# A change to a kernel

A Trainium2 kernel in Tile. Each change is traced through the code before it is run; then its result is given, and at the end why.

## The inputs

From the reference program:

~~~python
D_MODEL = 2048
BATCH = 1
SEQ = 256
DEPTH = 1
HEAD_DIM = 128
ATTN_GROUPS = ((128, 1), (512, 4), (2048, 16))
N_GROUPS = 3
ATTN_HEADS_PER_GROUP = 8
ATTN_QKV_WIDTH = N_GROUPS * ATTN_HEADS_PER_GROUP * HEAD_DIM
ATTN_OUT_WIDTH = ATTN_HEADS_PER_GROUP * HEAD_DIM
HGRN_HEADS = 8
HGRN_KEY_DIM = 128
HGRN_VAL_DIM = 128
HGRN_WIDTH = HGRN_HEADS * HGRN_KEY_DIM
HGRN_CHUNK = 64
ROPE_THETA = 10000.0
NORM_EPS = 1e-6
D_FF = -(-8 * D_MODEL // (3 * 256)) * 256
IN_COLS = 3 * ATTN_QKV_WIDTH + 4 * HGRN_WIDTH + 2 * D_MODEL
kernel_name = "hybrid_dilated_attn_hgrn2_gated_block"
_drawn_inputs = setup_inputs
def setup_inputs(seed: int = 0) -> dict:
    key = jax.random.key(seed)
    ks = jax.random.split(key, 16)
    f32 = jnp.float32
    def w(k, shape, fan_in):
        return jax.random.normal(k, shape, f32) * (fan_in ** -0.5)
    def gain(k, shape):
        return 1.0 + 0.02 * jax.random.normal(k, shape, f32)
    return {
        "x": jax.random.normal(ks[0], (BATCH, SEQ, D_MODEL), f32),
        "w_in": w(ks[1], (DEPTH, D_MODEL, IN_COLS), D_MODEL),
        "w_attn_branch": w(ks[2], (DEPTH, ATTN_OUT_WIDTH, D_MODEL), ATTN_OUT_WIDTH),
        "w_hgrn_branch": w(ks[3], (DEPTH, HGRN_HEADS * HGRN_VAL_DIM, D_MODEL), HGRN_HEADS * HGRN_VAL_DIM),
        "w_mix_out": w(ks[4], (DEPTH, D_MODEL, D_MODEL), D_MODEL),
        "hgrn_lower_bounds": 0.1 * jax.random.normal(ks[5], (DEPTH + 1, HGRN_WIDTH), f32),
        "hgrn_norm_gain": gain(ks[6], (DEPTH, HGRN_HEADS * HGRN_VAL_DIM)),
        "norm_mix_pre": gain(ks[7], (DEPTH, D_MODEL)),
        "norm_mix_post": gain(ks[8], (DEPTH, D_MODEL)),
        "w_ffn_gate_up": w(ks[9], (DEPTH, D_MODEL, 2 * D_FF), D_MODEL),
        "w_ffn_down": w(ks[10], (DEPTH, D_FF, D_MODEL), D_FF),
        "norm_ffn_pre": gain(ks[11], (DEPTH, D_MODEL)),
        "norm_ffn_post": gain(ks[12], (DEPTH, D_MODEL)),
    }
def setup_inputs(seed=0):
    import zlib
    import numpy as np
    out = dict(_drawn_inputs(seed))
    spreads = {}
    factors = {'hgrn_lower_bounds': 5.505,
     'hgrn_norm_gain': 3.56,
     'norm_mix_post': 3.467,
     'norm_ffn_pre': 3.494,
     'norm_ffn_post': 5.042}
    for name, (base, spread) in spreads.items():
        noise = np.random.default_rng([zlib.crc32(name.encode()), seed]).standard_normal(out[name].shape)
        drawn = base * np.exp(spread * noise) if base else spread * noise
        out[name] = __import__('jax').numpy.asarray(drawn.astype(out[name].dtype))
    for name, factor in factors.items():
        out[name] = (out[name] * factor).astype(out[name].dtype)
    return out
~~~

## The kernel

This version passes the check below. Parts that the changes do not touch are left out, as marked.

~~~python
from collections import deque
from contextlib import ExitStack
import numpy as np
import concourse.bacc as bacc
import concourse.bass as bass
import concourse.tile as tile
from concourse import mybir
from concourse._compat import with_exitstack
from concourse.bass_utils import run_bass_kernel_spmd
from concourse.masks import make_identity
F32 = mybir.dt.float32
F32R = mybir.dt.float32r
I32 = mybir.dt.int32
AF = mybir.ActivationFunctionType
OP = mybir.AluOpType
P = 128
S = 256
D = 2048
KD = D // P
FF = 5632
KF = FF // P
HD = 128
HW = 1024
EPS = 1e-6
QSCALE = HD ** -0.5
LEVELS = (1, 2, 4, 8, 16, 32)
COL_Q, COL_K, COL_V = 0, 3072, 6144
COL_QR, COL_FR, COL_IR, COL_GR = 9216, 10240, 11264, 12288
COL_GA, COL_GB = 13312, 15360
X7, H7 = tuple(range(5)), tuple(range(5))
MIX = [[(3, 0), (4, 0), (5, 0), (0, 1), (6, 0), (1, 1), (2, 0), (7, 0)],
       [(3, 0), (4, 0), (0, 1), (5, 0), (1, 1), (2, 0), (6, 0), (7, 0)]]
def order(steps):
    k = steps.count("7")
    return [(steps[:i].count(x) + k * (x == "8"), int(x == "7")) for i, x in enumerate(steps)]
EARLY = [order(x) for x in ["88878878", "87878787"] + ["87877877"] * 6 + ["88787787", "88787878"]]
FFN = [order(x) for x in ["88878787"] + ["87877877", "87877877", "87877877", "87877877", "87877877", "87877877", "87877877", "87877877", "87877877"]]
DOWN = [[((n + 16 * j) % 22, n in by7) for n in range(KF // 2)] for j, by7 in enumerate( ([4, 6, 8, 10, 12, 14, 16, 18], [0, 2, 4, 6, 8, 10, 12, 14, 16, 18]))]
TURN = 1
PAIRS = ((0, 0), (0, 1)), ((1, 0), (1, 1)), ("p1", "p6"), ("p5", "p7")
N_RAW, N_SPLIT, AHEAD, WARM, BRIDGE, LATER = 3, 3, 2, 8, 6, 16
BY_HAND = (2, 2)
N_F = 13
BESIDE, LAG = (2, 3, 4, 5, 6, 7), 22
WIDE_FQ, FLIP = 2, 1
KEPT_P, KEPT, KEPT_H = (18,), (6, 10), (16,)
READY, PACE, READY_IN, READY_TWICE = {(2, 1), (2, 3), (3, 1), (3, 3), (4, 1), (4, 3), (5, 1), (5, 3), (6, 1), (6, 3), (7, 1), (7, 3), (8, 1), (8, 3), (9, 1), (9, 3), (10, 1), (10, 3), (11, 6), (11, 10), (11, 14), (12, 4), (12, 8), (12, 12), (12, 16)}, (4, 6), ((-5, 0), (2, 110)), ((2, 64),)
class Block:
    def __init__(self, kind, w, nk, col, xs, evac, pre=None, mid=None, post=None):
        self.kind, self.w, self.nk, self.col = kind, w, nk, col
        self.xs, self.evac = xs, evac
        self.pre, self.mid, self.post = pre, mid, post
        self.per = 4 if kind == "W" else 2
        self.width = 1024 // self.per
        self.steps = nk // self.per
        self.banks, self.at, self.side = None, {}, None
class Wide:
    def __init__(self, w, cols, order, xs, seven, evac, prep=None, pre=None, post=None, turn=None):
        self.w, self.cols, self.order, self.xs, self.seven = w, cols, order, xs, seven
        self.evac, self.prep, self.pre, self.post, self.turn = evac, prep, pre, post, turn
        self.last7 = max((i for i, (m, s) in enumerate(order) if s), default=None)
        self.steps = len(order)
        self.bank, self.open, self.rest, self.flip, self.at = {}, set(), None, False, {}
        self.whole = True
class Step:
    def __init__(self, block, i, unit, half):
        self.block, self.i, self.unit, self.half = block, i, unit, half
        self.raw = self.parts = None
        self.home = self.rest = self.between = self.ready = self.sums = None
        self.last = i == block.steps - 1
@with_exitstack
def tile_hybrid_block(ctx: ExitStack, tc: tile.TileContext, t, out):
    nc = tc.nc
    PSUM = bass.MemoryType.PSUM
    cpool = ctx.enter_context(tc.tile_pool(name="cpool", bufs=1, reuse_waits="tile"))
    stream = ctx.enter_context(tc.tile_pool(name="stream", bufs=1, reuse_waits="tile"))
    rpool = ctx.enter_context(tc.tile_pool(name="rpool", bufs=1, reuse_waits="tile"))
    hpool = ctx.enter_context(tc.tile_pool(name="hpool", bufs=1, reuse_waits="tile"))
    dram = ctx.enter_context(tc.tile_pool(name="dram", bufs=1, space=bass.MemoryType.DRAM))
    ctx.enter_context(tc.manual_schedule())
    serial = [0]
    def nm(s):
        serial[0] += 1
        return f"{s}_{serial[0]}"
    def rslot(s):
        return rpool.tile([P, 1024], F32R, tag="r", bufs=16, name=nm(s))
    def hslot(s):
        return hpool.tile([P, 2, 512], F32, tag="h", bufs=4, name=nm(s))
    psum = {n: ctx.enter_context(ExitStack()) for n in ("acc", "aux")}
    banks_of = {}
    def banks(n, by):
        if banks_of.get(n, (None, None))[0] != by:
            psum[n].close()
            p = tc.tile_pool(
                name=nm(n), bufs=4 // by, space=PSUM, reuse_waits="tile",
                side="left" if n == "acc" else "right",
            )
            banks_of[n] = by, psum[n].enter_context(p)
        return banks_of[n][1]
    def bank_of(n):
        return banks(n, 1).tile([P, 512], F32, tag=n, name=nm(n))
    def pair_of(n):
        return banks(n, 2).tile([P, 2, 512], F32, tag=n, name=nm(n))
    def aux():
        return bank_of("aux")
    def acc_bank():
        return bank_of("acc")
    def p3(s, dtype, n, bufs, tag=None):
        return pool["now"].tile([P, n], dtype, tag=tag or s, bufs=bufs, name=nm(s))
    def four_e():
        return p3("e", F32, 2048, 1).rearrange("p (n c) -> p n c", n=4)
    def small(s, n=8, bufs=6):
        return cpool.tile([P, n], F32, tag=f"small{n}", bufs=bufs, name=nm(s))
    def mm(ps, lhsT, rhs, start, stop):
        nc.tensor.matmul(ps, lhsT, rhs, start=start, stop=stop, skip_group_check=True)
    def rsqrt_mean(dst, ss, n, bias=None):
        w = ss.shape[-1]
        v, y, a = (small(s)[:, :w] for s in ("v", "y", "a"))
        bias = bias or (eps[:, 0:1], eps[:, 1:2])
        nc.scalar.activation(y, ss, AF.Ln, scale=1.0 / n, bias=bias[0])
        nc.scalar.activation(y, y, AF.Exp, scale=-0.5)
        nc.vector.tensor_scalar(v, ss, -0.5 / n, bias[1], op0=OP.mult, op1=OP.add)
        if w == 1:
            nc.vector.scalar_tensor_tensor(out=a, in0=y, scalar=v, in1=y, op0=OP.mult, op1=OP.mult)
        else:
            nc.vector.tensor_mul(a, y, y)
            nc.vector.tensor_mul(a, a, v)
        nc.vector.scalar_tensor_tensor(
            out=dst, in0=a, scalar=1.5, in1=y, op0=OP.add, op1=OP.mult
        )
    stage = ctx.enter_context(ExitStack())
    pool = {}
    def enter(name):
        if name == "late":
            stage.pop_all().close()
        elif pool:
            pool["stack"].close()
        pool["stack"] = stage.enter_context(ExitStack())
        pool["now"] = pool["stack"].enter_context(
            tc.tile_pool(name=name, bufs=1, reuse_waits="tile")
        )
        pool["name"] = name
    kp = stage.enter_context(tc.tile_pool(name="kp", bufs=1, reuse_waits="tile"))
    enter("early")
    warm = kp.tile([P, 512], mybir.dt.bfloat16, name="warm")
    nc.vector.memset(warm, 0.0)
    ones = cpool.tile([P, P], F32R, name="ones")
    ident = cpool.tile([P, P], F32, name="ident")
    make_identity(nc, ident)
    nc.gpsimd.tensor_scalar(ones, ident, 0.0, 1.0, op0=OP.mult, op1=OP.add)
    eps = cpool.tile([P, 2], F32, name="eps")
    nc.gpsimd.memset(eps[:, 0:1], EPS)
    nc.gpsimd.memset(eps[:, 1:2], -0.5 * EPS)
    rowg = pool["now"].tile([48, P], F32, name="rowg")
    nc.scalar.dma_start(rowg[0:16], t["norm_mix_pre"][0].rearrange("(a p) -> a p", p=P))
    nc.scalar.preload_act_table_set("natural_log_exp_and_others")
    colg = cpool.tile([P, 56], F32, name="colg")
    r1c = cpool.tile([P, 2], F32, name="r1c")
    rzc = cpool.tile([P, 2], F32, name="rzc")
    r2c = cpool.tile([P, 2], F32, name="r2c")
    r3c = cpool.tile([P, 2], F32, name="r3c")
    def fslot(s):
        return pool["now"].tile([P, 1024], F32, tag="f", bufs=N_F, name=nm(s))
    def kslot(s):
        return kp.tile([P, 1024], F32, tag="qk", bufs=3, name=nm(s))
    def ptile(s):
        n = {"early": 4, "middle": 5, "late": 2}[pool["name"]]
        return pool["now"].tile([P, 512], F32, tag="p", bufs=n, name=nm(s))
    rowb = kp.tile([P, S], F32, name="rowb")
    cs = kp.tile([P, 2, S], F32, name="cs")
    gainr = kp.tile([P, HW], F32, name="gainr")
    tabs = kp.tile([P, 4, S], F32, name="tabs")
    bounds = kp.tile([P, 64], F32, name="bounds")
    lb, lb1 = bounds[:, :8], bounds[:, 8:16]
    masks = {}
    blocks, seq, units, extra = [], [], [], []
    def add(*args, **kw):
        b = Block(*args, **kw)
        b.unit0 = len(units)
        blocks.append(b)
        for c in range(b.steps):
            if c % 2 == 0:
                units.append([])
            seq.append(Step(b, c, len(units) - 1, c % 2))
            units[-1].append(seq[-1])
    def add_seven(*args, flip, whole=True, stage=None, **kw):
        b = Wide(*args, **kw)
        b.flip, b.whole, b.unit0, b.stage = flip, whole, len(units), stage
        b.plus = stage == "ffn"
        blocks.append(b)
        for i in range(b.steps):
            seq.append(Step(b, i, len(units), 0))
            units.append([seq[-1]])
    def add_wide(w, nk, col, xs, ev):
        for i in range(2):
            add("W", w, nk, col + 256 * i, xs, both_halves(ev, i))
    def both_halves(ev, i):
        def go(banks):
            s = ptile("sum").rearrange("p (h t) -> p h t", h=2)
            for n, ps in enumerate(banks):
                nc.scalar.activation(s[:, n, :], ps[:, S:], AF.Copy)
            for n, ps in enumerate(banks):
                nc.vector.tensor_add(s[:, n, :], ps[:, :S], s[:, n, :])
            yield from ev(i, s)
        return go
    def parts(st):
        return (slice(0, 512), slice(512, 1024)) if st is seq[0] else (slice(0, 1024),)
    def load(u, half):
        if u >= len(units) or half >= len(units[u]):
# ... lines 210 to 216 left out
        if type(b) is Wide:
            m, by7 = b.order[i]
            for g, col in enumerate(b.cols):
                src = b.w[2 * m * P : (2 * m + 2) * P, col : col + 512]
                nc.sync.dma_start(
# ... lines 222 to 224 left out
                if g == 0 and by7:
                    rows = b.w[(2 * m + 1) * P : (2 * m + 2) * P, col : col + 512]
                    nc.gpsimd.dma_start(raw[:, :512], rows, accum_op=OP.add)
            return
        st.raw = st.raw[:, half * 1024 : (half + 1) * 1024]
        rows = b.per * P
        src = b.w[i * rows : (i + 1) * rows, b.col : b.col + b.width]
        src = src.rearrange("(k p) c -> p k c", p=P)
        dst = st.raw.rearrange("p (k c) -> p k c", k=b.per)
# ... lines 234 to 237 left out
    def raw_slot(u):
        if any(u in x for x in extra):
            return p3("raw", F32, 2048, 1)
        return stream.tile([P, 2048], F32, tag="raw", bufs=N_RAW, name=nm("raw"))
# ... lines 242 to 250 left out
        for half in (0, 1) if len(units[u]) == 1 else (st.half,):
# ... lines 252 to 254 left out
    def wslot():
        return stream.tile([P, 2048], F32R, tag="w", bufs=N_SPLIT, name=nm("w"))
    def sums_home():
        return [p3(x, F32R, 1536, 1)[:, :1024] for x in ("dh", "dl")]
    def wlow():
        return p3("wl", F32R, 2048, 3)
# ... lines 261 to 264 left out
        raw = st.raw
# ... lines 266 to 301 left out
        b, raw = st.block, st.raw
# ... lines 303 to 329 left out
    def split_sums(st, flat, prep):
        hi, lo = (p3(x, F32R, 1536, 1) for x in ("dh", "dl"))
        nc.scalar.activation(hi, flat, AF.Copy)
        yield
        next(prep, None)
        nc.vector.tensor_sub(lo, flat, hi.bitcast(F32))
        st.parts += hi, lo
        later = [x for x in seq[st.n + 1 :] if type(x.block) is Wide and x.block.order[x.i][1]]
        if len(later) > 1 and later[1].ready is not None:
            get_ready(later[1])
    def get_ready(st):
        st.sums = sums_slot(st)
        nc.sync.dma_start(st.sums, st.ready)
    def sums_slot(st):
        n = [x for x in seq if x.block.__class__ is Wide and x.block.stage and x.block.order[x.i][1]]
        if len(H7) < 5 or st not in n:
            return p3("sum", F32, 1536, 1)
        return p3(("sum", "sum2")[n.index(st) % 2], F32, 1536, 1)
    def sums_before(steps):
        def one(st):
# ... lines 350 to 354 left out
            st.ready = dram.tile([P, 1536], F32, name=nm("ready"))
# ... lines 356 to 371 left out
    def multiply_wide(st, sides=(0, 1), groups=(0, 1)):
        b, i = st.block, st.i
        m, by7 = b.order[i]
        def prod(key, x, w, j, last=False):
            if key not in b.bank:
                side = "aux" if b.flip == (type(key) is not tuple) else "acc"
# ... lines 378 to 389 left out
        def act_of(s, k):
            return [x[:, s * P : (s + 1) * P] for x in b.xs(2 * m + k)[:2]]
# ... lines 392 to 437 left out
        b.rest = e
    def add_up(b):
        for keys in PAIRS[:2]:
            if b.whole:
                e = b.rest[:, 2 * keys[0][0] : 2 * keys[0][0] + 2]
                nc.vector.tensor_add(e, b.bank[keys], e)
                continue
            for s, g in keys:
                e = b.rest[:, 2 * s + g]
                nc.vector.tensor_add(e, b.bank[s, g], e)
    def seven_sums(f, dst):
        s = ptile("s").rearrange("p (n t) -> p n t", n=4)
        x = f.rearrange("p k (s t) -> p (k s) t", s=2)
        nc.vector.tensor_sub(s[:, :2, :], x[:, 0:4:3, :], x[:, 1:2, :].to_broadcast([P, 2, P]))
        nc.vector.tensor_add(s[:, 2, :], s[:, 1, :], x[:, 0, :])
        nc.vector.tensor_sub(s[:, 3, :], x[:, 2, :], s[:, 2, :])
        yield
        nc.scalar.activation(dst[:, 0], s, AF.Copy)
        yield
        nc.vector.tensor_sub(dst[:, 1], s, dst[:, 0].bitcast(F32))
    def pair_sums(x, which, store, slot):
        for m in which:
            f = ptile("f").rearrange("p (k t) -> p k t", k=2)
            xs = x.slots[m]
            nc.vector.tensor_add(f, xs[:, :, 0, :].bitcast(F32), xs[:, :, 1, :].bitcast(F32))
            dst = slot().rearrange("p (z n t) -> p z n t", z=2, n=4)
            yield from seven_sums(f, dst)
            store[m] = sums_of(dst)
            yield
    def sums_of(dst):
        return lambda n: (dst[:, 0, n, :], dst[:, 1, n, :])
    class Split:
        def __init__(self, s, nk, slot=rslot):
            self.flat, self.slots, self.there = [], [], set()
            for _ in range(nk // 2 if slot else 0):
                self.grow(slot(s))
        def grow(self, x):
            self.flat.append(x)
            self.slots.append(x.rearrange("p (k z t) -> p k z t", k=2, z=2))
        def __call__(self, k):
            x = self.slots[k // 2]
            both = self.flat[k // 2][:, k % 2 * 512 : k % 2 * 512 + 512]
            return x[:, k % 2, 0, :], x[:, k % 2, 1, :], both
        def f32(self, k):
            return self(k)[0].bitcast(F32)
        def put(self, n, src, timed=False):
            self.high(n, src, timed)
            self.low(n, src, timed)
        def high(self, n, src, timed=False):
            hi = self.slots[n][:, :, 0, :]
            if timed:
                hi, src = by_side(hi), in_time(src)
            nc.scalar.activation(hi, src, AF.Copy)
        def low(self, n, src, timed=False):
            hi, lo = (self.slots[n][:, :, z, :] for z in range(2))
            if timed:
                hi, lo, src = by_side(hi), by_side(lo), in_time(src)
            nc.vector.tensor_sub(lo, src, hi.bitcast(F32))
            self.there.add(n)
        def after(self, q):
            def x(k):
                while k // 2 not in self.there:
                    advance(q)
                return self(k)
            return x
        def turned(self, src, n0, n):
            for i in range(n):
                ps = aux()
                for kk in range(2):
                    for b in range(2):
                        at = kk * S + b * P
                        c = (2 * i + kk) * P
                        nc.tensor.transpose(ps[:, at : at + P], src[:, b, c : c + P], ident)
                yield
                self.put(n0 + i, ps.rearrange("p (k t) -> p k t", k=2))
    def transpose_in(src, gcol, dst, c, apart=False):
        ps = []
        for k in (2 * c, 2 * c + 1):
# ... lines 516 to 524 left out
        def high(kk):
            k = 2 * c + kk
            nc.scalar.activation(dst(k)[0], ps[kk], AF.Copy, scale=gcol[:, k : k + 1])
        def low(kk):
            k = 2 * c + kk
            nc.vector.scalar_tensor_tensor(
                out=dst(k)[1], in0=ps[kk], scalar=gcol[:, k : k + 1],
                in1=dst.f32(k), op0=OP.mult, op1=OP.subtract,
            )
# ... lines 534 to 536 left out
    def row_broadcast(dst, rc):
        ds = [small("diag", P, 2) for _ in range(2)]
        for b in range(2):
            nc.vector.tensor_scalar(ds[b], ident, rc[:, b : b + 1], None, op0=OP.mult)
        yield
        ps = aux()
        for b in range(2):
            mm(ps[:, b * P : (b + 1) * P], ones.bitcast(F32), ds[b], True, True)
        yield
        nc.scalar.activation(dst, ps[:, :S], AF.Copy)
    def by_side(x):
        return x.rearrange("p n (two j) -> p n two j", two=2)
    def in_time(x):
        return x.rearrange("p n (j two) -> p n two j", two=2)
    def by_rows(row, n):
        return row[:, None, :].to_broadcast([P, n, S])
    evacs, turns, lanes, work, done = deque(), deque(), [deque(), deque()], deque(), []
    ready = set()
    def advance(q):
        if q:
            try:
                next(q[0])
            except StopIteration:
                q.popleft()
                return
    def advance_lanes():
        for lane in lanes:
            if not lane and work:
                lane.append(work.popleft())
            advance(lane)
    def flush(q):
        q = deque(q) if type(q) is list else q
        while q:
            advance(q)
# ... lines 571 to 574 left out
    def load_x(j, lo=0, hi=512):
        nc.sync.dma_start(xt[j][:, :, lo:hi], xv[:, :, j * 512 + lo : j * 512 + hi])
    def sumsq(dst, pieces, first=0):
        for j, x in enumerate(pieces, first):
            for b in range(2):
                junk = ptile("junk")
                nc.scalar.activation(
                    junk, x[:, b, :], AF.Square, accum_out=dst[:, 4 * b + j : 4 * b + j + 1]
                )
                yield
    def add_parts(dst, ss):
        nc.vector.tensor_reduce(
            dst, ss.rearrange("p (b j) -> p b j", b=2), op=OP.add, axis=mybir.AxisListType.X
        )
# ... lines 589 to 600 left out
        ps = aux()
# ... lines 602 to 627 left out
    def keep_warm(n):
        ps = aux()
        for _ in range(n):
            mm(ps, warm[:, :P], warm, True, True)
    def start():
        keep_warm(WARM)
        ps = aux()
        nc.tensor.transpose(ps[:, :16], rowg[:16], ident[:16, :16])
        nc.vector.tensor_copy(colg[:, :16], ps[:, :16])
        high, low = transpose_in(xt, colg, xT, 0, True)
        for kk in range(2):
            high(kk)
# ... lines 640 to 645 left out
    def more_x(c):
        if c + 2 < KD // 2:
            transpose_in(xt, colg, xT, c + 2)
        else:
            lanes[1].append(waiting(3 * (c - 6), pair_sums(xT, X7[c - 6 : 4 : 2], x7, lambda: rslot("so"))))
    kept = {}
    def keep(key, width):
        kept[key] = dram.tile([S, width], F32, name=nm("kept"))
        return kept[key].rearrange("(p b) c -> p b c", b=2)
    def back(dst, key, lo, hi, timed=False):
        x = kept[key]
        x = x.rearrange("(b p) c -> p b c", b=2) if timed else x.rearrange("(p b) c -> p b c", b=2)
        nc.gpsimd.dma_start(dst, x[:, :, lo:hi])
    def evac_kept(key, fn):
        def go(b):
            dst = keep(key, 1024)
            add_up(b)
            yield
            for s in range(2):
                e = b.rest[:, 2 * s : 2 * s + 2].rearrange("p g c -> p (g c)")
                nc.scalar.activation(e, e, fn, scale=r1c[:, s : s + 1])
                nc.sync.dma_start(dst[:, s, :], e)
                yield
        return go
    def waiting(n, lane):
        for _ in range(n):
            yield
        yield from lane
    def end_early():
        flush(evacs)
        nc.scalar.preload_act_table_set("natural_log_exp_and_others")
        enter("middle")
        attnT.append(Split("attnT", 8))
        recT.append(Split("recT", 8, None))
        for half in range(2):
            gN[half] = hslot("g")
            back(gN[half], ("g", half), 0, 512, True)
            iN[half] = hslot("v")
            back(iN[half], "i", 512 * half, 512 * half + 512, True)
        for key, shape in (("lmask", [P, len(LEVELS), 64]), ("amask", [P, 2, 512])):
            masks[key] = pool["now"].tile(shape, F32, name=key)
            nc.gpsimd.dma_start(masks[key], t[key])
        for half in range(WIDE_FQ):
            lanes[half].append(waiting((2, LAG)[half], recurrence(half)))
        start_attention(0)()
    def values_back(half):
        for g in range(3):
            vN[half, g] = hslot("v") if half == 0 and g < 2 else nslot("v")
            back(vN[half, g], ("v", g), 512 * half, 512 * half + 512)
    def gate_back(key, j):
        gates[key, j] = nslot("gate") if (key, j) not in IN_R else sided(rslot("gate"))
        back(gates[key, j], (key, j // 2), j % 2 * 512, j % 2 * 512 + 512)
    fT, qT, gN, iN = {}, {}, {}, {}
    def evac_f(half):
        def ev(i, src):
            while "lb" not in ready:
                yield
            if i == 0:
                fT[half] = fslot("f").rearrange("p (h t) -> p h t", h=4)
            dst = fT[half]
            d = dst[:, 2 * i : 2 * i + 2, :]
            nc.vector.tensor_mul(in_time(d), by_side(src), by_side(by_rows(rowb, 2)))
            yield
            nc.scalar.activation(d, d, AF.Sigmoid)
            yield
            for h in (2 * i, 2 * i + 1):
                g = 4 * half + h
                nc.vector.tensor_scalar(
                    dst[:, h, :], dst[:, h, :], lb1[:, g : g + 1], lb[:, g : g + 1],
                    op0=OP.mult, op1=OP.add,
                )
        return ev
    def evac_fq(half):
        def go(b):
            add_up(b)
            yield
            e = b.rest
            for s in range(2):
                r, sig = r1c[:, s : s + 1], ptile("sig")
                nc.scalar.activation(sig, e[:, 2 * s + 1], AF.Sigmoid, scale=r)
                nc.scalar.activation(e[:, 2 * s], e[:, 2 * s], AF.Sigmoid, scale=r)
                nc.vector.scalar_tensor_tensor(
                    out=e[:, 2 * s + 1], in0=e[:, 2 * s + 1], scalar=r, in1=sig,
                    op0=OP.mult, op1=OP.mult,
                )
                yield
# ... lines 732 to 734 left out
    def turn_fq(half, g, e):
        def go(b):
            side = "aux" if b.flip else "acc"
            pair = pair_of(side) if b.whole else [bank_of(side) for _ in range(2)]
            dst = (fT, qT)[g][half] = rslot("fq").bitcast(F32).rearrange("p (h t) -> p h t", h=4)
            pss = [pair[:, i, :] if b.whole else pair[i] for i in range(2)]
            for i, ps in enumerate(pss):
                for kk in range(2):
                    for s in range(2):
                        at, c = kk * S + s * P, (2 * i + kk) * P
                        nc.tensor.transpose(ps[:, at : at + P], e[:, 2 * s + g, c : c + P], ident)
            for i, ps in enumerate(pss):
                ps = ps.rearrange("p (k t) -> p k t", k=2)
                if g:
# ... lines 749 to 757 left out
    def evac_qr(half, then=None):
        def ev(i, src):
            if i == 0:
                qT[half] = fslot("q").rearrange("p (h t) -> p h t", h=4)
            d = qT[half][:, 2 * i : 2 * i + 2, :]
            s = ptile("sig").rearrange("p (h t) -> p h t", h=2)
            nc.vector.tensor_mul(in_time(d), by_side(src), by_side(by_rows(rowb, 2)))
            yield
            nc.scalar.activation(s, d, AF.Sigmoid)
            yield
            nc.vector.tensor_mul(d, d, s)
            if i == 1 and then:
                then()
        return ev
    def evac_g(half):
        def go(banks):
            while "r1c" not in ready:
                yield
            dst, there = hslot("g"), keep(("g", half), 512)
            s = [ptile("sig") for _ in banks]
            for i, ps in enumerate(banks):
                nc.scalar.activation(s[i], ps, AF.Sigmoid, scale=r1c[:, i : i + 1])
                nc.scalar.activation(dst[:, i, :], ps, AF.Copy, scale=r1c[:, i : i + 1])
            for _ in range(1 if half == 0 else 5):
                yield
            for i in range(2):
                nc.vector.tensor_mul(dst[:, i, :], dst[:, i, :], s[i])
                nc.vector.tensor_mul(
                    dst[:, i, :], dst[:, i, :], gainr[:, half * 512 : (half + 1) * 512]
                )
                nc.gpsimd.dma_start(there[:, i, :], dst[:, i, :])
                yield
        return go
    IN_R = (("a", 2), ("a", 3))
    def sided(x):
        return x.bitcast(F32).rearrange("p (b c) -> p b c", b=2)
    def nslot(s):
        return sided(fslot(s))
    qkT, vN = {}, {}
    def evac_rope(key, o, tab, then=None):
        cos = tabs[:, tab, :]
        sin = tabs[:, tab + 1, :]
        def ev(i, src):
            if o == 0:
                slot = kslot if key[0] in (0, 3) else fslot
                qkT[key] = slot("qk").rearrange("p (h t) -> p h t", h=4)
            yield
            w = ptile("w").rearrange("p (h t) -> p h t", h=2)
            for m, n in ((0, 64), (64, 0)):
                nc.vector.tensor_mul(
                    w[m : m + 64], src[n : n + 64],
                    sin[n : n + 64, None, :].to_broadcast([64, 2, S]),
                )
                if m == 0:
                    yield
            yield
            nc.vector.tensor_mul(src, src, by_rows(cos, 2))
            nc.vector.tensor_add(qkT[key][:, o : o + 2, :], src, w)
            if then:
                then()
        return ev
    attnT, recT, heads_in = [], [], {}
    def attention(pair, hh):
        head = 2 * pair + hh
        yield
        while (head // 4, 2) not in vN:
            yield
        for par in range(2):
            own = slice(par * P, (par + 1) * P)
            ps = aux()
            for g in range(3):
                q, k = qkT[pair, g][:, hh, own], qkT[pair, g][:, 2 + hh, :]
                if g == 0:
                    mm(ps[:, :S], q, k, True, True)
                else:
                    mm(ps[:, P * (g + 1) : P * (g + 2)], q, k[:, own], True, True)
            yield
            p = ptile("p")
            m = small("m")
            nc.vector.tensor_tensor_reduce(
                out=p, in0=ps, in1=masks["amask"][:, par, :], scale=1.0, scalar=3e38,
                op0=OP.add, op1=OP.min, accum_out=m[:, 0:1],
            )
            nc.scalar.activation(p, p, AF.Exp, scale=-1.0, bias=m[:, 0:1], accum_out=m[:, 1:2])
            nc.vector.reciprocal(m[:, 2:3], m[:, 1:2])
            nc.vector.tensor_scalar(p, p, m[:, 2:3], None, op0=OP.mult)
            yield
            yield
            ps = aux()
            for c in range(4):
                cols = slice(c * P, (c + 1) * P)
                nc.tensor.transpose(ps[:, cols], p[:, cols], ident)
            yield
            pt = ptile("pt")
            nc.scalar.activation(pt, ps, AF.Copy)
            yield
            if pair not in heads_in:
                heads_in[pair] = aux()
            o = heads_in[pair][:, hh * S : (hh + 1) * S]
            for c in range(4):
                v = vN[head // 4, max(c - 1, 0)][:, c if c < 2 else par]
                v = v[:, head % 4 * P : (head % 4 + 1) * P]
                mm(o[:, own], v, pt[:, c * P : (c + 1) * P], c == 0, c == 3)
            yield
        hi, lo, _ = attnT[0](head)
        nc.scalar.activation(hi, o, AF.Copy)
        nc.vector.tensor_sub(lo, o, attnT[0].f32(head))
        done.append(head)
        yield
    def recurrence(half):
        q, f, g = qT[half], fT[half], gN[half]
        q = q.rearrange("p h t -> p (h t)")
        f = f.rearrange("p h t -> p (h t)")
        def spans(x, w):
            return x.rearrange("p (n w) -> p n w", w=w)
        kk, tot, at = fslot("kk"), fslot("tot"), fslot("at")
        nc.gpsimd.memset(at, 0.0)
        nc.vector.tensor_scalar(kk, f, -1.0, 1.0, op0=OP.mult, op1=OP.add)
        yield
        behind = []
        def step():
            for g in list(behind):
                if next(g, "end"):
                    behind.remove(g)
            yield
            if half == 1 and behind:
                yield
        def over_features(x, place):
# ... lines 886 to 888 left out
            def go():
                yield
                nc.scalar.activation(hi, x, AF.Copy)
                yield
                nc.vector.tensor_sub(lo, x, hi.bitcast(F32))
                yield
                yield
                banks = [aux() for _ in range(n // 512)]
                for i, ps in enumerate(banks):
                    for j, y in enumerate((hi, lo)):
                        mm(ps, ones, y[:, i * 512 : (i + 1) * 512], j == 0, j == 1)
                for ps, there in zip(banks, place):
                    yield
                    there(ps)
            behind.append(go())
        def put_own(i):
            return lambda ps: nc.vector.copy_predicated(
                at[:, i * 512 : (i + 1) * 512].rearrange("p (e t) -> p e t", e=4),
                ident[:, None, :].to_broadcast([P, 4, P]).bitcast(I32),
                ps.rearrange("p (e t) -> p e t", e=4),
            )
        def put(lev, w, part=None):
            mask = masks["lmask"][:, lev, :].rearrange("p (n w) -> p n w", w=1 << lev)
            if lev == 0:
                mask = mask[:, ::w, :]
            return lambda ps: nc.vector.copy_predicated(
                at.rearrange("p (e n w) -> p e n w", e=8, w=2 * w)[:, :, :, w:],
                mask[:, None, :, :].to_broadcast([P, 8, 64 // w, w]).bitcast(I32),
                ps.rearrange("p (e n w) -> p e n w", e=8, w=w),
            )
# ... lines 919 to 924 left out
        def by_hand(w):
            x = fslot("x")
            for i in range(w):
                nc.vector.tensor_mul(
                    spans(x[:, i * 512 : (i + 1) * 512], w),
                    spans(kk, 2 * w)[:, :, w - 1 - i : w - i].to_broadcast([P, 512 // w, w]),
                    spans(q, 2 * w)[:, :, w:],
                )
            over_features(x[:, : w * 512], [put(0, 1)] if w == 1 else [put(1, 2), put(0, 2)])
# ... lines 934 to 1042 left out
    def evac_rec_branch(j):
        def go(banks):
            part[j] = hslot("part")
            for i in range(2):
                nc.vector.tensor_mul(part[j][:, i, :], banks[i], gates["r", j][:, i, :])
                yield
        return go
    def evac_attn_branch(j):
        def go(banks):
            if not yT:
                yT.append(Split("yT", KD))
            y, g = part[j], gates["a", j]
            for i in range(2):
                nc.vector.tensor_mul(g[:, i, :], banks[i], g[:, i, :])
            yield
            for i in range(2):
                nc.vector.tensor_add(y[:, i, :], y[:, i, :], g[:, i, :])
            yield
            turns.append(yT[0].turned(y, 2 * j, 2))
        return go
    def sums_of_y():
        while 1 not in yT[0].there:
            yield
        yield from pair_sums(yT[0], (0, 1), y7, lambda: rslot("so"))
    zg, hx, gpost, zss = {}, {}, [], []
    h_t, hT, y7 = {}, [], {}
    def begin_late():
        flush(lanes[1])
        enter("late")
    def begin_mix():
        flush(evacs)
        nc.scalar.preload_act_table_set("natural_log_exp_and_others")
        zss.append(small("zss"))
# ... lines 1076 to 1094 left out
    def mix_sum(j, i, b):
        e = b.rest[:, 2 * i + j % 2]
        nc.vector.tensor_add(e, b.bank[i, j % 2], e)
    def mix_square(j, i, b):
        sq = zss[0][:, 4 * i + j : 4 * i + j + 1]
        nc.scalar.activation(ptile("junk"), b.rest[:, 2 * i + j % 2], AF.Square, accum_out=sq)
    def mix_gain(j, i, b):
        if j not in zg:
            zg[j] = sided(rslot("zg"))
        nc.vector.tensor_mul(
            zg[j][:, i, :], b.rest[:, 2 * i + j % 2],
            gpost[j // 2][:, (j % 2) * 512 : (j % 2 + 1) * 512],
        )
    def evac_mix(b):
        at = [(j, i) for i in range(2) for j in range(2)]
        add_up(b)
        yield
        for j, i in at:
            mix_square(j, i, b)
            mix_gain(j, i, b)
            yield
    def norm_of_mix(i, base):
        sq = zss[0][:, 4 * i + 3 : 4 * i + 4]
        rsqrt_mean(rzc[:, i : i + 1], sq, D, base)
    def residual(j, lo=0, hi=512, sides=(0, 1), spread=True):
        if j not in h_t:
            h_t[j] = hslot("h")
        h = h_t[j]
        for i in sides:
# ... lines 1124 to 1127 left out
            else:
                nc.vector.scalar_tensor_tensor(
                    out=h[:, i, lo:hi], in0=z, scalar=r, in1=x, op0=OP.mult, op1=OP.add
                )
    def residual_of(m, sides=(0, 1), spread=True):
        residual(m // 2, m % 2 * 256, m % 2 * 256 + 256, sides, spread)
    def turn_side(c, i):
        ps = acc_bank()
        at = [(2 * c + kk, slice(kk * P, (kk + 1) * P)) for kk in range(2)]
# ... lines 1137 to 1139 left out
        def high():
            for k, x in at:
                gain = colg[:, 16 + k : 17 + k]
                nc.scalar.activation(hT[0](k)[0][:, to], ps[:, x], AF.Copy, scale=gain)
        def low():
            for k, x in at:
                nc.vector.scalar_tensor_tensor(
                    out=hT[0](k)[1][:, to], in0=ps[:, x], scalar=colg[:, 16 + k : 17 + k],
                    in1=hT[0].f32(k)[:, to], op0=OP.mult, op1=OP.subtract,
                )
# ... lines 1150 to 1226 left out
    def more_h(c):
        if c + 2 < KD // 2:
            transpose_in(h_t, colg[:, 16:32], hT[0], c + 2)
        if c + 4 < KD // 2:
            residual_of(c + 4)
        if c == 6:
            lanes[1].append(pair_sums(hT[0], H7[:4], h7, lambda: p3("so", F32R, 1024, 4)))
    def second_norm():
# ... lines 1235 to 1247 left out
        if len(H7) > 4:
            for n in range(len(H7) - 2):
                kept["h", n] = dram.tile([P, 1024], F32, name=nm("kept"))
                nc.gpsimd.dma_start(kept["h", n], h_t[n].rearrange("p b c -> p (b c)"))
    def more_sums():
        for n in range(len(H7) - 2):
            h_t.pop(n)
        slot = lambda: hslot("so").rearrange("p b c -> p (b c)").bitcast(F32R)
        lanes[1].append(pair_sums(hT[0], H7[4:], h7, slot))
    def h_back():
        for n in range(len(H7) - 2):
            h_t[n] = hslot("h")
            nc.gpsimd.dma_start(h_t[n].rearrange("p b c -> p (b c)"), kept["h", n])
    act_t, gate_t, h7 = [], {}, {}
    def aslot(s):
        n = len(act_t)
        if len(H7) > 4 and n in (8, 9):
            x = hslot(s).rearrange("p b c -> p (b c)")
        else:
            x = rslot(s).bitcast(F32) if n < 8 else p3(s, F32, 1024, 1 if len(H7) > 4 else 3)
        return x.rearrange("p (k t) -> p k t", k=4)
    def turn_act(u, b):
        if len(u) == 1:
            return lambda: u[0](b)
        dst = aslot("act")
        act_t.append(dst)
        side = "aux" if b.flip else "acc"
        pair = pair_of(side) if b.whole else [bank_of(side) for _ in range(2)]
        return lambda: turn_into(dst, pair, u, b.whole)
    def turn_into(dst, pair, u, whole):
        for i in range(2):
            ps = pair[:, i, :] if whole else pair[i]
# ... lines 1280 to 1291 left out
        src = banks
# ... lines 1293 to 1302 left out
    def evac_first_up(banks):
        e = gate_t[0]
        for i in range(2):
            nc.vector.tensor_mul(e[:, 2 * i + 1], banks[i], e[:, 2 * i])
        turns.append([e[:, 1], e[:, 3]])
        yield
    def evac_ffn(b):
        add_up(b)
        yield
        e = b.rest
        for s in range(2):
            nc.scalar.activation(e[:, 2 * s], e[:, 2 * s], AF.Silu, scale=r2c[:, s : s + 1])
        yield
        nc.vector.tensor_mul(e[:, 1:4:2], e[:, 1:4:2], e[:, 0:4:2])
        turns.append([e[:, 1], e[:, 3]])
    fss, fz, fpost, parts_of, a7 = [], {}, [], {}, {}
    def begin_down():
        fss.append(small("fss"))
        for j in range(2):
            fpost.append(rslot("fpost").bitcast(F32))
            nc.scalar.dma_start(
                fpost[j],
                t["norm_ffn_post"][:, j * 1024 : (j + 1) * 1024].to_broadcast([P, 1024]),
            )
# ... lines 1327 to 1350 left out
    def act(k):
        return parts_of[k // 2](k % 2)
    def down_sum(j, i, b):
        f = b.rest[:, 2 * i + j % 2]
        nc.vector.tensor_add(f, b.bank[i, j % 2], f)
    def down_square(j, i, b):
        sq, r2 = fss[0][:, 4 * i + j : 4 * i + j + 1], r2c[:, i : i + 1]
        nc.scalar.activation(
            ptile("junk"), b.rest[:, 2 * i + j % 2], AF.Square, scale=r2, accum_out=sq
        )
    def down_gain(j, i, b):
        if i == 0:
            fz[j] = p3("fz", F32, 1024, 4, "so").rearrange("p (b c) -> p b c", b=2)
        nc.vector.scalar_tensor_tensor(
            out=fz[j][:, i, :], in0=b.rest[:, 2 * i + j % 2], scalar=r2c[:, i : i + 1],
            in1=fpost[j // 2][:, (j % 2) * 512 : (j % 2 + 1) * 512],
            op0=OP.mult, op1=OP.mult,
        )
    def evac_down(b):
        parts = [(j, i) for i in range(2) for j in range(2)]
        add_up(b)
        yield
        for j, i in parts:
            down_square(j, i, b)
            down_gain(j, i, b)
            yield
    def so_far_of(ss, i):
        b = small("base")
        nc.vector.tensor_reduce(
            b[:, 0:1], ss[:, 4 * i : 4 * i + 3], op=OP.add, axis=mybir.AxisListType.X
        )
        nc.vector.tensor_scalar(b[:, 0:1], b[:, 0:1], 1.0 / D, EPS, op0=OP.mult, op1=OP.add)
        nc.vector.tensor_scalar(b[:, 1:2], b[:, 0:1], -0.5, None, op0=OP.mult)
        return b[:, 0:1], b[:, 1:2]
# ... lines 1385 to 1393 left out
        def store(j, lo=0, hi=512, eng=nc.sync):
            z = fz[j][:, i, lo:hi]
            nc.vector.scalar_tensor_tensor(
                out=z, in0=z, scalar=r3, in1=h_t[j][:, i, lo:hi], op0=OP.mult, op1=OP.add
            )
            eng.dma_start(ov[:, i, j * 512 + lo : j * 512 + hi], z)
# ... lines 1400 to 1406 left out
    def start_recurrence(half):
        return lambda: lanes[0].append(recurrence(half))
    def start_attention(pair):
        def go():
            work.extend(attention(pair, h) for h in range(2))
        return go
    def heads(k):
        while k not in done:
            advance_lanes()
        return attnT[0](k)
    for half in range(2):
        add("N", w_in, KD, COL_GR + 512 * half, xT, evac_g(half),
            mid=(lambda: transpose_in(xt, colg, xT, 1)) if half == 0 else None,
            post=more_x if half == 0 else None)
    def rope_block(pair, g, o):
        col, tab = (COL_K, 2) if o else (COL_Q, 0)
        then = start_attention(pair) if pair and o and g == 2 else None
        add("W", w_in, KD, col + 1024 * g + 256 * pair, xT,
            both_halves(evac_rope((pair, g), o, tab, then), 0))
    def rest_of_sums():
        flush(lanes[1])
        lanes[1].append(pair_sums(xT, X7[4:], x7, lambda: rslot("so")))
    ropes = [(pair, g, o) for pair in range(4) for g in range(3) for o in (0, 2)]
    early = [(COL_GA, ("a", 0), AF.Sigmoid), (COL_GB, ("r", 0), AF.Sigmoid),
             (COL_GA + 1024, ("a", 1), AF.Sigmoid), (COL_GB + 1024, ("r", 1), AF.Sigmoid)]
# ... lines 1432 to 1448 left out
    for half in range(WIDE_FQ, 2):
# ... lines 1450 to 1457 left out
    for j, (key, n) in enumerate((("r", 2), ("a", 0), ("a", 2))):
# ... lines 1459 to 1491 left out
    before = sums_before([
        st for st in seq if type(st.block) is Wide and (blocks.index(st.block) - mix_last - 2, st.i) in READY
    ])
# ... lines 1495 to 1500 left out
        first_j.at[4] = more_sums
        blocks[-1].at[6] = h_back
    later = []
    def ahead(n):
# ... lines 1505 to 1523 left out
        else:
            split(st)
        def rest():
            next(parts, None)
            load_behind(st)
# ... lines 1529 to 1610 left out
_INS = [
# ... lines 1612 to 1622 left out
    amask = np.full((P, 2, 512), 1e30, np.float32)
    j = np.arange(P)
    for par in range(2):
# ... lines 1626 to 1631 left out
    lmask = np.zeros((P, len(LEVELS), 64), np.float32)
# ... lines 1633 to 1636 left out
def kernel(**inputs):
# ... lines 1638 to 1644 left out
    for name, a in arrays.items():
        args[name] = nc.dram_tensor(
            f"in_{name}", a.shape, mybir.dt.from_np(a.dtype), kind="ExternalInput"
        ).ap()
    out = nc.dram_tensor("out_0_dram", (1, S, D), F32, kind="ExternalOutput").ap()
# ... lines 1650 to 1654 left out
~~~

## The check

Each version is built for the chip and then run in the instruction-level simulator with its race detector on. The run must end, and the outputs must be finite and agree with the reference within bounds. A version can fail by a data race, a semaphore race, a deadlock, NaN or inf, wrong values, a read of memory that it has not written, or a refusal by the build. The simulator fills memory that was never written with NaN and refuses most reads of bytes that still belong to an earlier tile. Tile gives a tile its slot at its first write; tiles of one tag take their slots in the order in which the code first writes them, while other ready work may be reordered; a deadlock over slots is found when the kernel is built. The race detector takes semaphore waits and drains, with what follows from them, as order. Queue order serves between TensorE's matmuls and transposes, except in the row-tile case below; on another engine it does not order a compute instruction's write after an earlier compute instruction's read, whatever the distance. It also counts as data races, when nothing orders them, two engines on one PSUM bank and 32-partition quadrant, reads included; two matmuls from different row tiles of one tiling mode into one bank and quadrant; and two Pool instructions in which different Q7 cores both read or both write the same 16 partitions, the cores being counted from each operand's start partition. A wait on an engine's compute instruction covers its earlier compute instructions. Most reads of SBUF or PSUM bytes last written under another tensor's name are refused, padding included.

## Change 1, to the kernel above

~~~diff
--- before.py
+++ after.py
@@ -684,14 +684,28 @@
             back(iN[half], "i", 512 * half, 512 * half + 512, True)
         for key, shape in (("lmask", [P, len(LEVELS), 64]), ("amask", [P, 2, 512])):
             masks[key] = pool["now"].tile(shape, F32, name=key)
-            nc.gpsimd.dma_start(masks[key], t[key])
+            if key == "lmask":
+                nc.gpsimd.dma_start(masks[key], t[key])
+        for par in range(2):
+            for n in range(2):
+                dst, src = (x[:, par, n * S : (n + 1) * S] for x in (masks[key], t[key]))
+                nc.gpsimd.dma_start(
+                    dst.rearrange("p (h c j) -> p h c j", h=2, c=2),
+                    src.rearrange("p (c h j) -> p h c j", h=2, c=2),
+                )
         for half in range(WIDE_FQ):
             lanes[half].append(waiting((2, LAG)[half], recurrence(half)))
         start_attention(0)()
     def values_back(half):
-        for g in range(3):
-            vN[half, g] = hslot("v") if half == 0 and g < 2 else nslot("v")
-            back(vN[half, g], ("v", g), 512 * half, 512 * half + 512)
+        cols = slice(512 * half, 512 * half + 512)
+        x = [kept["v", g] for g in range(3)]
+        near = x[0].rearrange("(h j b) c -> b j h c", h=2, b=2)
+        rows = [y.rearrange("(h j b) c -> h j b c", h=2, b=2) for y in x]
+        for n in range(3):
+            dst = vN[half, n] = hslot("v") if half == 0 and n < 2 else nslot("v")
+            for i in range(2):
+                src = rows[1 + i][n - 1] if n else near[i]
+                nc.gpsimd.dma_start(dst[64 * i : 64 * i + 64], src[:, :, cols])
     def gate_back(key, j):
         gates[key, j] = nslot("gate") if (key, j) not in IN_R else sided(rslot("gate"))
         back(gates[key, j], (key, j // 2), j % 2 * 512, j % 2 * 512 + 512)
@@ -822,43 +836,73 @@
         yield
         while (head // 4, 2) not in vN:
             yield
-        for par in range(2):
+        q, k = ([qkT[pair, g][:, x + hh, :] for g in range(3)] for x in (0, 2))
+        m, p, pss = small("m"), [], []
+        def scores(par):
             own = slice(par * P, (par + 1) * P)
             ps = aux()
-            for g in range(3):
-                q, k = qkT[pair, g][:, hh, own], qkT[pair, g][:, 2 + hh, :]
-                if g == 0:
-                    mm(ps[:, :S], q, k, True, True)
-                else:
-                    mm(ps[:, P * (g + 1) : P * (g + 2)], q, k[:, own], True, True)
-            yield
-            p = ptile("p")
-            m = small("m")
+            keys = k[0].rearrange("p (b h j) -> p h b j", b=2, h=2)
+            mm(ps[:, :S], q[0][:, own], keys, True, True)
+            rest = ps[:, S:].rearrange("p (h g j) -> p g h j", h=2, g=2)
+            for g in (1, 2):
+                keys = k[g][:, own].rearrange("p (h j) -> p h j", h=2)
+                mm(rest[:, g - 1], q[g][:, own], keys, True, True)
+            pss.append(ps)
+        def exps(par):
+            p.append(ptile("p"))
             nc.vector.tensor_tensor_reduce(
-                out=p, in0=ps, in1=masks["amask"][:, par, :], scale=1.0, scalar=3e38,
-                op0=OP.add, op1=OP.min, accum_out=m[:, 0:1],
+                out=p[par], in0=pss[par], in1=masks["amask"][:, par, :], scale=1.0, scalar=3e38,
+                op0=OP.add, op1=OP.min, accum_out=m[:, par : par + 1],
             )
-            nc.scalar.activation(p, p, AF.Exp, scale=-1.0, bias=m[:, 0:1], accum_out=m[:, 1:2])
-            nc.vector.reciprocal(m[:, 2:3], m[:, 1:2])
-            nc.vector.tensor_scalar(p, p, m[:, 2:3], None, op0=OP.mult)
-            yield
-            yield
+            nc.scalar.activation(
+                p[par], p[par], AF.Exp, scale=-1.0, bias=m[:, par : par + 1],
+                accum_out=m[:, 2 + par : 3 + par],
+            )
+        def divide(par):
+            r = m[:, 4 + par : 5 + par]
+            nc.vector.reciprocal(r, m[:, 2 + par : 3 + par])
+            nc.vector.tensor_scalar(p[par], p[par], r, None, op0=OP.mult)
+        def turned(far):
             ps = aux()
-            for c in range(4):
-                cols = slice(c * P, (c + 1) * P)
-                nc.tensor.transpose(ps[:, cols], p[:, cols], ident)
-            yield
-            pt = ptile("pt")
-            nc.scalar.activation(pt, ps, AF.Copy)
-            yield
-            if pair not in heads_in:
-                heads_in[pair] = aux()
-            o = heads_in[pair][:, hh * S : (hh + 1) * S]
-            for c in range(4):
-                v = vN[head // 4, max(c - 1, 0)][:, c if c < 2 else par]
-                v = v[:, head % 4 * P : (head % 4 + 1) * P]
-                mm(o[:, own], v, pt[:, c * P : (c + 1) * P], c == 0, c == 3)
-            yield
+            for i in range(2):
+                for par in range(2):
+                    at = (2 * i + par) * P
+                    c = (2 * far + i) * P
+                    nc.tensor.transpose(ps[:, at : at + P], p[par][:, c : c + P], ident)
+            return ps
+        scores(0)
+        yield
+        scores(1)
+        exps(0)
+        yield
+        exps(1)
+        divide(0)
+        yield
+        divide(1)
+        yield
+        yield
+        near = turned(False)
+        yield
+        far = turned(True)
+        yield
+        for x, ps in zip(p, (near, far)):
+            nc.scalar.activation(x, ps, AF.Copy)
+        yield
+        if pair not in heads_in:
+            heads_in[pair] = aux()
+        o = heads_in[pair][:, hh * S : (hh + 1) * S]
+        def late(x):
+            return x.rearrange("p (b h j) -> p b h j", b=2, h=2)[:, :, 1, :]
+        v = [vN[head // 4, n][:, :, head % 4 * P : (head % 4 + 1) * P] for n in range(3)]
+        mm(o, v[0][:, 0], p[0][:, :S], True, False)
+        mm(late(o), v[0][:, 1], late(p[0][:, S:]), False, False)
+        for par in range(2):
+            at = slice(par * P, (par + 1) * P)
+            mm(o[:, at], v[1][:, par], p[1][:, at], False, False)
+            late_q = slice(par * P + 64, (par + 1) * P)
+            far_q = slice(S + par * P + 64, S + (par + 1) * P)
+            mm(o[:, late_q], v[2][:, par], p[1][:, far_q], False, par == 1)
+        yield
         hi, lo, _ = attnT[0](head)
         nc.scalar.activation(hi, o, AF.Copy)
         nc.vector.tensor_sub(lo, o, attnT[0].f32(head))
~~~

### Trace

1. Hunks in order.
 - `end_early`: `amask` is loaded by four Pool DMAs, one per (par, 256-column half), with 64-column blocks permuted. `lmask` still takes one DMA.
 - `values_back`: each `vN[half, n]` is filled by two 64-partition DMAs from `kept["v", g]`. The tags are unchanged (`h` or `f`).
 - `attention`: both parities are in flight together. It now uses one `m`, two `ptile("p")` kept to the end, two score banks, `near`/`far` aux banks, and the value matmuls reordered. The bufs of `p` (5 in "middle") and of aux (4 banks) are unchanged.

2. Mask loop. Does `key` after the loop name the right tensor? Its last value is "amask", whose tile was made in the last trip. For par=0, n=0, columns 0..255 of t are read as (c h j) and written as (h c j). Source block c=1,h=0 (columns 128..191) lands at h=0,c=1 (columns 64..127). The four DMAs cover 2 x 512 columns, so nothing stays unwritten.

3. Scores. Does the column order match? `k[0]` viewed as (b h j) -> h b j yields 256 columns in the order h,b,j, which is the mask's n=0 half. `rest` is (h g j), and g=1 writes h=0 at columns 256..319 and h=1 at 384..447. g=2 writes 320..383 and 448..511. That is the mask's n=1 half, all 512 columns are written, and `start=True` overwrites each. The first matmul has a moving operand [P,2,2,64] against an output [P,256]: 256 elements each, one partition dimension and at most three free ones. The Trainium skill describes 4-D tensor layouts. It does not say whether the builder wants equal ranks, so a small doubt stays.

4. Values. `near[b]` is [j, h, c] with token 128h+2j+b, put at partition 64b+j, index h. Near chunk h after a transpose has keys at partition 64b+j, so they agree. For n=1, i=0 the source is `rows[1][0]`: group 1, h=0, [j, b, c], at partitions 0..63. With i=1 group 2 goes to 64..127, and n=2 takes h=1. The far chunk has partition 64(g-1)+j, which agrees. Both halves of all three tiles are filled. The old code also required all three `kept["v", g]` before the call could finish.

5. Transposes and copies. `turned(False)` takes p[par] chunks 0 and 1 into (2i+par)*128, and `turned(True)` takes chunks 2 and 3. The copy `nc.scalar.activation(x, ps, AF.Copy)` overwrites p[0] only after both sets of transposes are issued, and Tile orders that write after those reads. So p[0] holds near and p[1] far.

6. Accumulation. The first `mm(o, ..., True, False)` writes all 256 columns of this head. The following ones add to set bits: late queries of both parities with h=1, then per parity the far h=0 and late far h=1. Skipping early queries on h=1 keys is causal and loses only zeros. `start=True` clears the bits of the whole bank, so could the other head's group be open? No yield stands between the six matmuls, and the finished head only has data, which clearing keeps. The values hold.

7. `m`: columns 0/1 minima, 2/3 sums, 4/5 reciprocals, all disjoint. It is first written in `exps(0)`, and one tile replaces two per head, but it is held across two yields, where each old one was last read before the next yield.

8. Now slots, numbering the generator's advances: t1 scores(0); t2 scores(1), exps(0); t3 exps(1), divide(0); t4 divide(1); t5 empty; t6 near; t7 far; t8 copies; t9 value matmuls; t10 final split. The `p` tiles live t2..t9 and t3..t9. Formerly a `p` was read last by the transposes, before `pt` was first written, so one slot per head sufficed. Now it is two per head throughout.

9. Who else takes tag `p` in "middle"? `both_halves` takes "sum", held through `ev`. In `evac_rope`, `w` is written while `src` (sum) is still needed for the final multiply and add, so two are live. `start_attention(pair)` puts two heads in `work`. `advance_lanes` gives one to each idle lane in the same call, so the heads run in step. That gives 4 + 2 = 6 against bufs 5, where the old code had 2 + 2 = 4.

10. Can that meeting occur? Rope blocks of the next pair follow at once in `ropes`. A W block with nk=16 has four steps, so its evacuation falls about four steps after the previous one, inside t3..t9 if lanes advance about once per step. The driver of the advances is left out, as is the recurrence body that decides when lane 1 is free. So this is likely, not certain.

11. Would the sixth tile merely be late? `w` is first written on VectorE, whose instructions `tc.manual_schedule()` keeps in the order written. Freeing a `p` needs the t9 matmuls on TensorE. MATMULs keep program order, and those issued before t9 include block steps whose low parts VectorE makes by subtraction, queued behind the waiting write. `AHEAD = 2` covers about two steps while t5 to t9 is four. The circle closes: VectorE waits for a slot, and TensorE waits for VectorE.

12. Aux banks, 4 in all. In step, two heads at t7 hold near+far twice, which is 4, and `heads_in` comes at t9 after the copies: just fits. With lane 1 still in `recurrence(1)` and lane 0 on head 1, `heads_in[0]` (1) plus near, far (2) plus the recurrence's `banks = [aux() for _ in range(n // 512)]`, 2 for a 1024-wide operand, is 5. The old sum was 1+1+2 = 4. `there(ps)` follows on later yields, so the recurrence's second bank stays held past the allocation. Whether the phases meet again depends on hidden lines, but this is a second independent way into the same failure.

13. Weighing. Layouts, masks, values, accumulation and coverage agree, so wrong values or NaN are not expected. The remaining weak points are the unchanged 5 `p` slots and 4 aux banks against doubled holdings per head. Neither meeting is proved from the printed lines alone. The forecast is a slot deadlock found when the kernel is built, with a clean pass as the alternative if the phases miss each other.

Verdict before the run: it deadlocks (chance of passing: 45 in 100).

### Result

The version deadlocked.

~~~text
DeadlockException: Deadlock detected!
Tile raw_877_6035 (needed by I-6036, InstDMACopy from kernel.py::237) is waiting for a slot of tag 'raw' of pool 'stream' (bufs=3); all of that tag's slots are held by raw_844_5817, raw_850_5876, raw_865_5952.
Tile junk_881_6062 (needed by I-6063, InstActivation from kernel.py::1052) is waiting for a slot of tag 'p' of pool 'middle' (bufs=5); all of that tag's slots are held by p_857_5911, p_863_5944, p_867_5975, p_871_6009, sum_880_6055.
If the tiles on a line above must be live at the same time, raise bufs= for their tag or give some of them another tag.
  line 1694, in kernel: with tile.TileContext(nc) as tc:
~~~

## Trying a fix

Steps 8 to 11 found it. Tag `p` of "middle" (bufs=5) is held by p_857, p_863, p_867, p_871 and sum_880; junk_881 is the sixth tile, instead of `w`. The raw line follows. Each head needs one slot more: seven, paid for by `gainr`, which printed code reads only in "early".

~~~diff
--- before.py
+++ after.py
@@ -165,9 +165,9 @@
         return kp.tile([P, 1024], F32, tag="qk", bufs=3, name=nm(s))
     def ptile(s):
-        n = {"early": 4, "middle": 5, "late": 2}[pool["name"]]
+        n = {"early": 4, "middle": 7, "late": 2}[pool["name"]]
         return pool["now"].tile([P, 512], F32, tag="p", bufs=n, name=nm(s))
     rowb = kp.tile([P, S], F32, name="rowb")
     cs = kp.tile([P, 2, S], F32, name="cs")
-    gainr = kp.tile([P, HW], F32, name="gainr")
+    gainr = pool["now"].tile([P, HW], F32, name="gainr")
     tabs = kp.tile([P, 4, S], F32, name="tabs")
     bounds = kp.tile([P, 64], F32, name="bounds")
~~~

Two slots more give back what the two heads now hold beyond the old code. They cost 4096 bytes per partition in "middle", which is what `gainr` frees there; "early" keeps its total. `end_early` flushes `evacs` before that pool closes, so `evac_g` is finished. The risks are a left-out later reader of `gainr` and the aux count of step 12, which the first deadlock may have hidden. A pass looks somewhat likelier than not. Chance of passing: 66 in 100.

The patched version was refused by the build.

~~~text
ValueError: Unable to balance aps with more than 3 dims for APs amask_4187 and in_amask with shapes [128, 4, 1, 64] and [128, 2, 2, 64]; aps [[1024, 128], [64, 4], [1, 1], [1, 64]] and [[1024, 128], [64, 2], [128, 2], [1, 64]]
  Generated at kernel.py:692
  line 1694, in kernel: with tile.TileContext(nc) as tc:
~~~

### A second try, on top of the first

The slot message no longer appears; the first try ended at another fault that the deadlock had hidden. The refusal concerns one `amask` DMA at kernel.py:692. With `h=2, c=2` the source is a partition dimension plus [2, 2, 64], and the swap of `c` and `h` leaves none of these to merge. The contiguous destination, shown as [128, 4, 1, 64], is cut to match, and the source alone makes four dimensions against the limit of 3. Step 2 checked the permutation, not this limit. A repair can keep the permutation in DMAs of three dimensions. Fixing `h` leaves partition, `c` and `j` on both sides. The `values_back` DMAs already have partition, one row index and columns, so they need no cut. Splitting at the DMA leaves the mask input and the score order alone.

~~~diff
--- before.py
+++ after.py
@@ -690,8 +690,9 @@
             for n in range(2):
                 dst, src = (x[:, par, n * S : (n + 1) * S] for x in (masks[key], t[key]))
-                nc.gpsimd.dma_start(
-                    dst.rearrange("p (h c j) -> p h c j", h=2, c=2),
-                    src.rearrange("p (c h j) -> p h c j", h=2, c=2),
-                )
+                for h in range(2):
+                    nc.gpsimd.dma_start(
+                        dst.rearrange("p (h c j) -> p h c j", h=2, c=2)[:, h],
+                        src.rearrange("p (c h j) -> p h c j", h=2, c=2)[:, h],
+                    )
         for half in range(WIDE_FQ):
             lanes[half].append(waiting((2, LAG)[half], recurrence(half)))
~~~

Eight DMAs now each move [128, 2, 64], within the limit, and together still write all 1024 mask columns in the same order. The four added Pool DMAs touch disjoint columns. What stays open is whether a matmul may take a [P, 2, 2, 64] operand against a [P, 256] output, and whether a race or a value fault appears once the kernel runs. A pass is somewhat likelier than not. Chance of passing: 68 in 100.

The patched version passed the check.

The pass confirms that seven `p` slots suffice, that the build accepts `gainr` in the early pool, and that DMAs with fixed `h` keep the mask right. The patched version was not run on a chip. It cures both faults for the check. In "middle" the two added slots take the 4096 bytes per partition that `gainr` held there, and the mask takes eight DMAs instead of four. No run tested six slots, or `gainr` left in `kp`. That only "early" reads `gainr` was partly a guess at left-out lines.

## Why change 1 failed

A tile cannot be placed while all slots of its tag are held; the deadlock message states this. The old loop took one parity at a time and could release `p` once the transposes had read it, so a head needed one slot fewer.

The second fault is a limit on one DMA: the build could not balance two access patterns with more than 3 dimensions. That rule comes from the refusal. Before the change, `amask` was loaded whole by one unpermuted copy.

On a chip. The build stops while the instructions are being ordered, so no program exists and nothing reaches a chip.

The trace in hindsight. Steps 8 and 9 decided the first fault: two `p` tiles per head, against slots shared with the rope evacuation. The sixth tile foreseen in step 9 was `w`, first written on VectorE. The message names `junk_881`, needed by an `InstActivation`, so the write that waits is ScalarE's, and the circle of step 11, with VectorE waiting for the slot, is not the one that closed.

Step 9's heads running "in step", step 10's timing and step 11's reading of `AHEAD = 2` rested on left-out lines or a guess. The message shows four `p` tiles held at once, which fits two heads with two each; it does not show why they could not be released. The second way into a deadlock in step 12, a fifth aux bank, was not met: the patched version keeps the same aux banks and order in `attention` and passes.

Step 2 holds for the permutation, and the passing run bears it out, but the number of dimensions of the mask DMA was not counted there, so step 13 was wrong to leave only the slots and the aux banks as weak points. The doubt of step 3 about unequal ranks in the matmul is settled by the same run: the build takes them.

To carry over. When a generator is changed to keep two tiles of a shared tag across more yields, multiply by the generators that can run together and add the evacuation and junk tiles of that tag that can be live at the same time before comparing with its bufs. A larger sum is a warning: it deadlocks only where the release of a slot depends on work behind the tile that waits. When a DMA is given a permutation, count the dimensions left on each side after merging, the partition included.
